# Transformer block: RMSNorm, attention, RWKV-7 mixing, PEER experts, final norm

A Trainium2 kernel in Tile, and a series of changes to it. Each change is traced through the code, then its result is given.

`products` streams the input-projection weights in halves, splits each into `hi` and `lo` parts, and accumulates three TensorE products per slice in PSUM. Each group of three results starts an `rwkv` or `attn` generator. `step_all` advances the oldest live generators one segment, up to their next `yield`, between slices of the main stream, while `e` and `m` tokens limit how many occupy each phase. Tiles come from tagged slots in SBUF pools and single or paired PSUM banks, so data edges and slot waits order the engines. Afterwards `output` applies `w_out`, the product-key scores choose 16 experts per head, gates are scattered into `gate_d`, and a dense pass over all experts plus a final norm writes `out`.

## The inputs

The reference program's inputs, by name, type and shape:

~~~text
x: float32 [1, 256, 2048]
norm1_g: float32 [1, 2048]
w_in: float32 [1, 2048, 6592]
rwkv_mu: float32 [1, 3520]
rwkv_w0: float32 [1, 1024]
rwkv_w2: float32 [1, 96, 1024]
rwkv_a0: float32 [1, 1024]
rwkv_a2: float32 [1, 96, 1024]
rwkv_g2: float32 [1, 256, 1024]
rwkv_k_k: float32 [1, 1024]
rwkv_k_a: float32 [1, 1024]
rwkv_r_k: float32 [1, 16, 64]
rwkv_ln_g: float32 [1, 1024]
rwkv_ln_b: float32 [1, 1024]
w_out: float32 [1, 2048, 2048]
norm2_g: float32 [1, 2048]
peer_wq: float32 [1, 2048, 2048]
peer_sub_keys: float32 [1, 8, 2, 128, 128]
peer_u: float32 [1, 16384, 2048]
peer_v: float32 [1, 16384, 2048]
final_g: float32 [2048]
~~~

## The kernel

This version passes the check below.

~~~python
import math
from contextlib import ExitStack
import numpy as np
import concourse.bass as bass
import concourse.tile as tile
from concourse import mybir
from concourse._compat import with_exitstack
F32 = mybir.dt.float32
F32R = mybir.dt.float32r
BF16 = mybir.dt.bfloat16
I32 = mybir.dt.int32
U32 = mybir.dt.uint32
AF = mybir.ActivationFunctionType
ALU = mybir.AluOpType
AX = mybir.AxisListType
PSUM = bass.MemoryType.PSUM
DRAM = bass.MemoryType.DRAM
P = 128
S = 256
D = 2048
KT = D // P
HK = KT // 2
AH = 8
RJ = 8
CH = 64
NC = S // CH
LOR = 96
EPS = 1e-6
GN_EPS = 64 * 1e-5
CDEC = math.exp(-0.5)
NKEY = 128
TOPK = 16
NEXP = NKEY * NKEY
BIG = -1e30
C_N1, C_N2, C_NF = 0, 16, 32
C_MR, C_MK, C_MV, C_MW, C_MA, C_MG = 48, 56, 64, 72, 73, 74
C_W0, C_A0, C_KK, C_KA, C_RK, C_LG, C_LB = 76, 84, 92, 100, 108, 116, 124
NCOL = 132
K_ID, K_BO, K_ONE = 0, 128, 256
K_MSK = 384
K_LV = K_MSK + 320
K_M1T = K_LV + 6 * 128
K_HM = K_M1T + 128
K_RS = K_HM + 128
K_AL = K_RS + NC * (CH + 1)
K_IO = K_AL + 512
K_T = K_IO + 16
NK = K_T + 2
def consts():
    c = np.zeros((P, NK), np.float32)
    p = np.arange(P)
    c[:, K_ID:K_ID + P] = np.eye(P)
    c[:, K_BO:K_BO + P] = (p[:, None] // 64 == p[None] // 64)
    c[:, K_ONE:K_ONE + P] = 1.0
    same = p[:, None] // 64 == p[None] // 64
    c[:, K_MSK:K_MSK + P] = same & (p[:, None] < p[None])
    c[:, K_MSK + P:K_MSK + 192] = (p[:, None] % 64) <= np.arange(64)[None]
    c[:, K_MSK + 192:K_MSK + 256] = (p[:, None] % 64) < np.arange(64)[None]
    c[:, K_MSK + 256:K_MSK + 320] = (p[:, None] % 64) <= np.arange(64)[None]
    for i in range(6):
        n = 1 << i
        lv = (p[:, None] // (2 * n) == p[None] // (2 * n)) & (p[:, None] % (2 * n) >= n) & (p[None] % (2 * n) < n)
        c[:, K_LV + i * P:K_LV + (i + 1) * P] = lv
        if i == 0:
            c[:, K_M1T:K_M1T + P] = lv.T
    c[:, K_HM:K_HM + P] = (p[:, None] // 64 == np.arange(P)[None] // 64)
    rs = np.ones((P, NC, CH + 1), np.float32)
    rs[:, :, 0] = 0
    c[:, K_RS:K_RS + NC * (CH + 1)] = rs.reshape(P, -1)
    for t in range(2):
        q = p + t * P
        dist = q[:, None] - np.arange(S)[None]
        c[:, K_AL + t * S:K_AL + (t + 1) * S] = np.where(dist >= 0, -dist, BIG)
    c[:, K_IO:K_IO + 16] = np.arange(16)[None]
    c[:, K_T] = p
    c[:, K_T + 1] = p + P
    return c
def col128(a):
    return np.asarray(a).reshape(-1, P).T
def blocks(w, width):
    n = w.shape[1] // width
    return np.ascontiguousarray(w.reshape(2, HK, P, n, width).transpose(3, 0, 2, 1, 4))
def pack(x, norm1_g, w_in, rwkv_mu, rwkv_w0, rwkv_w2, rwkv_a0, rwkv_a2, rwkv_g2,
         rwkv_k_k, rwkv_k_a, rwkv_r_k, rwkv_ln_g, rwkv_ln_b, w_out, norm2_g,
         peer_wq, peer_sub_keys, peer_u, peer_v, final_g):
    A = lambda a: np.asarray(a)
    w = A(w_in)[0]
    o = 3 * 1024
    mu = A(rwkv_mu)[0]
    cols = np.zeros((P, NCOL), np.float32)
    cols[:, C_N1:C_N1 + 16] = col128(A(norm1_g)[0])
    cols[:, C_N2:C_N2 + 16] = col128(A(norm2_g)[0])
    cols[:, C_MR:C_MR + 24] = col128(mu[:3072])
    cols[:LOR, C_MW] = mu[3072:3072 + LOR]
    cols[:LOR, C_MA] = mu[3072 + LOR:3072 + 2 * LOR]
    cols[:, C_MG:C_MG + 2] = col128(mu[3072 + 2 * LOR:])
    for c, a in ((C_W0, rwkv_w0), (C_A0, rwkv_a0), (C_KK, rwkv_k_k), (C_KA, rwkv_k_a),
                 (C_RK, rwkv_r_k), (C_LG, rwkv_ln_g), (C_LB, rwkv_ln_b)):
        cols[:, c:c + 8] = col128(A(a)[0])
    rw = w[:, o:o + 3072]
    u = A(peer_u)[0]
    return {
        "x": np.ascontiguousarray(A(x)[0].reshape(S, KT, P).transpose(2, 1, 0)),
        "cols": cols,
        "consts": consts(),
        "w_lora": blocks(w[:, o + 3072:o + 3072 + 2 * LOR], LOR),
        "w_gate": blocks(w[:, o + 3072 + 2 * LOR:], P),
        "w_rkv": blocks(np.ascontiguousarray(rw.reshape(D, 3, RJ, P).transpose(0, 2, 1, 3)).reshape(D, -1), P),
        "w_qkv": blocks(np.ascontiguousarray(w[:, :o].reshape(D, 3, AH, P).transpose(0, 2, 1, 3)).reshape(D, -1), P),
        "w2": np.ascontiguousarray(A(rwkv_w2)[0]),
        "a2": np.ascontiguousarray(A(rwkv_a2)[0]),
        "g2": np.ascontiguousarray(A(rwkv_g2)[0].reshape(2, P, 1024).transpose(1, 0, 2)),
        "x_rows": np.ascontiguousarray(A(x)[0]),
        "final_g": np.ascontiguousarray(A(final_g)),
        "w_out": np.ascontiguousarray(A(w_out)[0].reshape(KT // 2, 2, P, 4, 512).transpose(3, 0, 2, 1, 4)),
        "wq": blocks(A(peer_wq)[0], P),
        "sk": np.ascontiguousarray(A(peer_sub_keys)[0].transpose(3, 0, 1, 2).reshape(P, 16, NKEY)),
        "u": np.ascontiguousarray(u.reshape(NKEY, NKEY, 2, HK, P).transpose(1, 2, 4, 3, 0)),
        "v": np.ascontiguousarray(A(peer_v)[0].reshape(NKEY, NKEY, D)),
    }
_INS = ["x", "cols", "consts", "w_lora", "w_gate", "w_rkv", "w_qkv", "w2", "a2", "g2",
        "x_rows", "final_g", "w_out", "wq", "sk", "u", "v"]
@with_exitstack
def block_kernel(ctx: ExitStack, tc: tile.TileContext, x, cols, consts, w_lora, w_gate, w_rkv, w_qkv,
                 w2, a2, g2, x_rows, final_g, w_out, wq, sk, u, v, out, dbg=None, stage=9):
    nc = tc.nc
    dbg = dbg or {}
    T = S
    SYNC = mybir.DependencyInfo(mybir.DependencyClass.Sync, mybir.DependencyReason.DATA)
    cp = ctx.enter_context(tc.tile_pool(name="cp", bufs=1))
    dp = ctx.enter_context(tc.tile_pool(name="dp", bufs=1, space=DRAM))
    raws = ctx.enter_context(tc.tile_pool(name="raws", bufs=3))
    spl = ctx.enter_context(tc.tile_pool(name="spl", bufs=2))
    mp = ctx.enter_context(tc.tile_pool(name="mp", bufs=1))
    gate_d = dp.tile([NEXP * T, 1], F32, name="gate_d")
    h_d = dp.tile([S, D], F32, name="h_d")
    def cc(base, j=0):
        return cs[:, base + j:base + j + 1]
    halves = []
    for i in range(2):
        halves += [(w_lora[m, i].rearrange("p k c -> p (k c)"), HK * LOR) for m in range(2)]
    for w, n in ((w_gate, 2), (w_rkv, 3 * RJ), (w_qkv, 3 * AH)):
        halves += [(w[m, i].rearrange("p k c -> p (k c)"), HK * P) for m in range(n) for i in range(2)]
    KP = (4, 5, 6, 7, 0, 1, 2, 3)
    halves += [(w_out[m, i].rearrange("p k c -> p (k c)"), 1024) for m in range(4) for i in KP]
    if stage >= 3:
        halves += [(wq[m, i].rearrange("p k c -> p (k c)"), HK * P) for m in range(KT) for i in range(2)]
        halves += [(u[m, i].rearrange("p k c -> p (k c)"), HK * P) for m in range(NKEY) for i in range(2)]
        halves += [(v[:, m, i * 1024:(i + 1) * 1024], HK * P) for m in range(NKEY) for i in range(2)]
    state = {"next": 0, "ready": [], "pools": [spl]}
    def prefetch():
        if state["next"] >= len(halves):
            return
        src, n = halves[state["next"]]
        state["next"] += 1
        raw = raws.tile([P, HK * P], F32, tag="raw", name="raw")
        nc.sync.dma_start(raw[:, :n], src)
        pool = state["pools"][state["next"] % len(state["pools"])]
        if isinstance(pool, tuple):
            hi, lo = pool
        else:
            hi = pool.tile([P, HK * P], F32R, tag="whi", name="whi")
            lo = pool.tile([P, HK * P], F32R, tag="wlo", name="wlo")
        nc.scalar.activation(hi[:, :n], raw[:, :n], AF.Copy)
        state["dve"] = nc.vector.tensor_tensor(lo[:, :n], raw[:, :n], hi[:, :n].bitcast(F32), op=ALU.subtract)
        state["ready"].append((hi, lo))
    def half():
        while len(state["ready"]) < 2 and state["next"] < len(halves):
            prefetch()
        return state["ready"].pop(0)
    def gemm_half(ps, width, xh, xl, kts, first, last):
        hi, lo = half()
        for k, kt in enumerate(kts):
            a, b = hi[:, k * width:(k + 1) * width], lo[:, k * width:(k + 1) * width]
            nc.tensor.matmul(ps, a, xh(kt), start=first and k == 0, stop=False)
            nc.tensor.matmul(ps, a, xl(kt), start=False, stop=False)
            nc.tensor.matmul(ps, b, xh(kt), start=False, stop=last and k == HK - 1)
            if k % 4 == 3:
                yield
    def together(pss, width, xh, xl):
        for i in range(2):
            for ps in pss:
                yield from gemm_half(ps, width, xh, xl, range(i * HK, (i + 1) * HK), i == 0, i == 1)
    def gemm(ps, width, xh, xl):
        for i in range(2):
            yield from gemm_half(ps, width, xh, xl, range(i * HK, (i + 1) * HK), i == 0, i == 1)
    def split(hi, lo, src):
        nc.scalar.activation(hi, src, AF.Copy)
        nc.vector.tensor_tensor(lo, src, hi.bitcast(F32), op=ALU.subtract)
    def split_scaled(hi, lo, src, col):
        nc.scalar.activation(hi, src, AF.Copy, scale=col)
        nc.vector.scalar_tensor_tensor(lo, src, col, hi.bitcast(F32), op0=ALU.mult, op1=ALU.subtract)
    TW = NC * (CH + 1)
    XB = 2
    RING = {"x": 4, "e": 12, "n": 6, "r": 3, "k": 3, "v": 3, "y": 2, "b": 2}
    def tmp(name, ring="e"):
        return w1.tile([P, TW], F32, tag="t" + ring, bufs=RING[ring], name=name)
    eps_t = cp.tile([P, 1], F32, name="eps_t")
    nc.vector.memset(eps_t, EPS)
    warm1 = cp.tile([P, 1], F32, name="warm1")
    nc.scalar.activation(warm1, eps_t, AF.Sqrt)
    cs = cp.tile([P, NCOL], F32, name="cs")
    nc.sync.dma_start(cs, cols)
    xT = mp.tile([P, KT, S], F32, tag="mh", name="xT")
    ml = mp.tile([P, KT, S], F32R, tag="ml", name="ml")
    spare = [tuple(ml[:, 8 * i + 4 * q:8 * i + 4 * q + 4, :].rearrange("p k s -> p (k s)") for q in range(2)) for i in range(2)]
    state["pools"] = [spl, spl] + spare
    for q in range(8):
        nc.sync.dma_start(xT[:, 2 * q:2 * q + 2, :], x[:, 2 * q:2 * q + 2, :])
        if q in (0, 3, 7):
            prefetch()
    kb = cp.tile([P, 384], F32, name="kb")
    ident, bones, ones = kb[:, 0:128], kb[:, 128:256], kb[:, 256:384]
    xps = ExitStack()
    xp = xps.enter_context(tc.tile_pool(name="xp", bufs=1))
    ph1 = ExitStack()
    p1 = ph1.enter_context(tc.tile_pool(name="p1", bufs=1))
    w1 = ph1.enter_context(tc.tile_pool(name="w1", bufs=1))
    pps = ExitStack()
    pp = pps.enter_context(tc.tile_pool(name="pp", bufs=1, space=PSUM))
    BANKS = {"gm": 2, "mm": 1, "pw": 1, "px": 1, "pc": 1, "ch": 2}
    def bank(tag, shape=None):
        return pp.tile(shape or [P, S], F32, tag=tag, bufs=BANKS[tag], name="ps_" + tag)
    xh = xp.tile([P, KT, S], F32R, tag="xh", name="xh")
    xl = xp.tile([P, KT, S], F32R, tag="xl", name="xl")
    xhk, xlk = (lambda kt: xh[:, kt, :]), (lambda kt: xl[:, kt, :])
    rstd1 = p1.tile([P, S], F32, name="rstd1")
    for kt in range(KT):
        split_scaled(xh[:, kt, :], xl[:, kt, :], xT[:, kt, :], cc(C_N1, kt))
    def spread(dst, sums, make):
        ps = bank("mm")
        for t in range(2):
            r_ = make([P, 2])
            nc.vector.tensor_reduce(r_[:, 0:1], sums[t], axis=AX.X, op=ALU.add)
            nc.scalar.activation(r_[:, 0:1], r_[:, 0:1], AF.Sqrt, scale=1.0 / D, bias=eps_t)
            nc.vector.reciprocal(r_[:, 1:2], r_[:, 0:1])
            dg = make([P, P])
            nc.vector.tensor_scalar(dg, ident, r_[:, 1:2], None, op0=ALU.mult)
            yield
            nc.tensor.matmul(ps[:, t * P:(t + 1) * P], ones, dg, start=(t == 0), stop=(t == 1), skip_group_check=True)
        nc.scalar.activation(dst, ps, AF.Copy)
    for kt in range(KT):
        sq = rstd1 if kt == 0 else tmp("sq1")[:, :S]
        nc.gpsimd.tensor_tensor(sq, xT[:, kt, :], xT[:, kt, :], op=ALU.mult)
        if kt:
            nc.gpsimd.tensor_tensor(rstd1, rstd1, sq, op=ALU.add)
    def first_norm():
        ps = bank("mm")
        nc.tensor.matmul(ps, ones, rstd1, start=True, stop=True)
        sd1 = tmp("sd1", "x")[:, :S]
        nc.scalar.activation(sd1, ps, AF.Sqrt, scale=1.0 / D, bias=eps_t)
        nc.vector.reciprocal(rstd1, sd1)
    mh = mp.tile([P, KT, S], F32R, tag="mh", name="mh")
    kr = p1.tile([P, NK - 384], F32, name="kr")
    def kc(base, n):
        return kr[:, base - 384:base - 384 + n]
    bo64 = p1.tile([P, P], F32, name="bo64")
    gneps = p1.tile([P, 1], F32, name="gneps")
    nc.vector.memset(gneps, GN_EPS)
    lor = p1.tile([P, 4, S], F32, name="lor")
    zt = p1.tile([P, 256], F32, name="zt")
    nc.gpsimd.memset(zt, 0.0)
    wms = [p1.tile([P, NC, P], F32, name=f"wm{i}") for i in range(1, 6)]
    for w in wms:
        nc.gpsimd.memset(w, 0.0)
    W = lambda name, shape, bufs=1: w1.tile(shape, F32, tag=name, bufs=bufs, name=name)
    def c4(t):
        return t.rearrange("p (c t) -> p c t", c=NC)
    mska = kc(K_MSK, 128).rearrange("p (h t) -> p h t", h=2).unsqueeze(1).to_broadcast([P, 2, 2, CH])
    mskr = kc(K_MSK + 128, 192).unsqueeze(1).to_broadcast([P, 2, 192])
    hm = kc(K_HM, 128).rearrange("p (h t) -> p h t", h=2)
    hm4 = hm.unsqueeze(1).to_broadcast([P, NC, 2, CH])
    hm2 = lambda t: t.unsqueeze(1).to_broadcast([P, 2, CH])
    idb = ident.unsqueeze(1).to_broadcast([P, NC, 128])
    def bd(dst, src):
        nc.gpsimd.tensor_tensor(dst.rearrange("p c (h t) -> p c h t", h=2),
                                src.unsqueeze(2).to_broadcast([P, NC, 2, CH]), hm4, op=ALU.mult)
    def mixed(ps, width, mucol, dst):
        ext = tmp("ext", "x")[:, :S + 1]
        nc.gpsimd.memset(ext[:width, 0:1], 0.0)
        nc.vector.tensor_tensor(ext[:width, 1:], ps[:width], rstd1[:width], op=ALU.mult)
        df = tmp("df", "x")[:, :S]
        nc.gpsimd.tensor_tensor(df[:width], ext[:width, :S], ext[:width, 1:], op=ALU.subtract)
        nc.vector.scalar_tensor_tensor(dst, df[:width], mucol[:width], ext[:width, 1:], op0=ALU.mult, op1=ALU.add)
    def rwkv(j, r, k, vv):
        cols_j = slice(j * P, (j + 1) * P)
        while tokens["e"] < 1:
            yield
        tokens["e"] -= 1
        l2 = W("l2", [P, 2, P], 2)
        nc.gpsimd.dma_start(l2[:LOR, 0, :], w2[:, cols_j])
        nc.gpsimd.dma_start(l2[:LOR, 1, :], a2[:, cols_j])
        ps = bank("mm")
        nc.tensor.matmul(ps, l2[:LOR, 0, :], lor[:LOR, 0, :], start=True, stop=True)
        sg = tmp("sg").rearrange("p (c t) -> p c t", c=NC)
        nc.gpsimd.memset(sg[:, :, 0:1], 0.0)
        nc.scalar.activation(sg[:, :, 1:], c4(ps), AF.Sigmoid, bias=cc(C_W0, j))
        yield
        ps = bank("mm")
        nc.tensor.matmul(ps, l2[:LOR, 1, :], lor[:LOR, 1, :], start=True, stop=True)
        a = tmp("a")[:, :S]
        nc.scalar.activation(a, ps, AF.Sigmoid, bias=cc(C_A0, j))
        sq = tmp("sq")[:, :S]
        nc.scalar.activation(sq, k, AF.Square, scale=cc(C_KK, j))
        yield
        cum = tmp("cum").rearrange("p (c t) -> p c t", c=NC)
        nc.vector.tensor_tensor_scan(cum.rearrange("p c t -> p (c t)"), kc(K_RS, TW),
                                     sg.rearrange("p c t -> p (c t)"), 0.0, op0=ALU.mult, op1=ALU.add)
        md = W("md", [P, NC, 1], 3)
        nc.vector.tensor_copy(md, cum[:, :, 32:33])
        xm = tmp("xm").rearrange("p (c t) -> p c t", c=NC)
        nc.vector.tensor_tensor(xm, cum, md.to_broadcast([P, NC, CH + 1]), op=ALU.subtract)
        fs = W("fs", [P, NC - 1, 1], 3)
        nc.vector.tensor_tensor(fs, xm[:, 0:NC - 1, CH:CH + 1], md[:, 1:NC], op=ALU.add)
        ps = bank("mm")
        nc.tensor.matmul(ps, bones, sq, start=True, stop=True)
        pf = tmp("pf").rearrange("p (c t) -> p c t", c=NC)
        nc.scalar.activation(pf, xm, AF.Exp, scale=-CDEC)
        pi = c4(tmp("pi")[:, :S])
        nc.scalar.activation(pi, xm[:, :, 1:], AF.Exp, scale=CDEC)
        fc = W("fc", [P, NC - 1, 1], 3)
        nc.scalar.activation(fc, fs, AF.Exp, scale=-CDEC)
        nr = tmp("nr")[:, :S]
        nc.scalar.activation(nr, ps, AF.Sqrt)
        yield
        am = tmp("am")[:, :S]
        nc.vector.tensor_scalar(am, a, 1.0, cc(C_KA, j), op0=ALU.subtract, op1=ALU.mult)
        k2 = tmp("k2")[:, :S]
        nc.vector.scalar_tensor_tensor(k2, am, 1.0, k, op0=ALU.add, op1=ALU.mult)
        while tokens["m"] < 1:
            yield
        tokens["m"] -= 1
        ar = W("ar", [P, NC, 128], 2)
        nc.vector.tensor_tensor(ar[:, :, CH:], c4(r), pf[:, :, 1:], op=ALU.mult)
        kt_ = c4(tmp("kt_")[:, :S])
        nc.vector.tensor_tensor(kt_, c4(k2), pi, op=ALU.mult)
        kbd = W("B", [P, NC, 128], 6)
        bd(kbd, kt_)
        yield
        nc.vector.tensor_scalar(nr, nr, 1e-12, None, op0=ALU.max)
        rn = tmp("rn")[:, :S]
        nc.vector.reciprocal(rn, nr)
        kk = tmp("kk")[:, :S]
        nc.vector.scalar_tensor_tensor(kk, k, cc(C_KK, j), rn, op0=ALU.mult, op1=ALU.mult)
        al = ar[:, :, 0:CH]
        nc.vector.tensor_tensor(al, c4(kk), pf[:, :, 0:CH], op=ALU.mult)
        yield
        kb_ = tmp("kb_")[:, :S]
        nc.vector.tensor_tensor(kb_, kk, a, op=ALU.mult)
        nb = c4(tmp("nb")[:, :S])
        nc.vector.scalar_tensor_tensor(nb, c4(kb_), -1.0, pi, op0=ALU.mult, op1=ALU.mult)
        nbd = W("B", [P, NC, 128], 6)
        bd(nbd, nb)
        vbd = W("B", [P, NC, 128], 6)
        bd(vbd, c4(vv))
        rk = tmp("rk")[:, :S]
        nc.vector.scalar_tensor_tensor(rk, r, cc(C_RK, j), k2, op0=ALU.mult, op1=ALU.mult)
        yield
        ps = bank("mm")
        nc.tensor.matmul(ps, bones, rk, start=True, stop=True)
        bon = tmp("bon", "b")[:, :S]
        nc.vector.tensor_tensor(bon, vv, ps, op=ALU.mult)
        tokens["e"] += 1
        yield
        M = W("M", [P, NC, 320], 2)
        for q in range(0, NC, 2):
            pc = bank("pc", [P, 4, 128])
            for c in range(2):
                for i, src in enumerate((nbd, kbd)):
                    nc.tensor.matmul(pc[:, 2 * c + i, :], src[:, q + c, :], ar[:, q + c, :],
                                     start=c + i == 0, stop=c + i == 2, skip_group_check=True)
            pc2 = pc.rearrange("p (c i) n -> p c (i n)", c=2)
            nc.vector.tensor_tensor(M[:, q:q + 2, 0:128].rearrange("p a (h t) -> p a h t", h=2),
                                    pc2[:, :, 0:CH].unsqueeze(2).to_broadcast([P, 2, 2, CH]), mska, op=ALU.mult)
            nc.vector.tensor_tensor(M[:, q:q + 2, 128:320], pc2[:, :, CH:], mskr, op=ALU.mult)
            yield
        XT = W("XT", [P, NC, 128], 2)
        lv = lambda i: kc(K_LV + i * 128, 128)
        nc.vector.tensor_tensor(XT, M[:, :, 0:128], kc(K_M1T, 128).unsqueeze(1).to_broadcast([P, NC, 128]),
                                op=ALU.mult)
        nc.vector.tensor_tensor(XT, XT, idb, op=ALU.add)
        yield
        tm = [nbd, kbd, vbd]
        for i, src in enumerate((nbd, kbd, vbd)):
            pt = bank("pc", [P, NC, 128])
            for c in range(NC):
                nc.tensor.transpose(pt[:, c, :], src[:, c, :], ident)
            nc.scalar.activation(src, pt, AF.Copy)
            yield
        for i in range(1, 6):
            n = 1 << i
            nblk = P // (2 * n)
            lo_ = lambda t: t.rearrange("p c (b z i) -> p c b z i", z=2, i=n)[:, :, :, 0, :]
            hi_ = lambda t: t.rearrange("p c (b z i) -> p c b z i", z=2, i=n)[:, :, :, 1, :]
            o4 = lambda t: t.rearrange("p c (b i) -> p c b i", i=n)
            wm = wms[i - 1]
            X = W("X", [P, NC, 128], XB)
            nc.vector.transpose(X.rearrange("p c s -> p (c s)"), XT.rearrange("p c s -> p (c s)"))
            pw = bank("pw", [P, NC, CH])
            for c in range(NC):
                nc.tensor.matmul(o4(pw)[:, c], M[:, c, 0:128], lo_(X)[:, c], start=(c == 0), stop=(c == NC - 1),
                                 skip_group_check=True)
            nc.vector.tensor_tensor(lo_(wm), o4(pw), lo_(lv(i).unsqueeze(1)).to_broadcast([P, NC, nblk, n]), op=ALU.mult)
            yield
            px = bank("px", [P, NC, CH])
            for c in range(NC):
                nc.tensor.matmul(o4(px)[:, c], wm[:, c, :], hi_(XT)[:, c], start=(c == 0), stop=(c == NC - 1),
                                 skip_group_check=True)
            nc.vector.tensor_tensor(hi_(XT), hi_(XT), o4(px), op=ALU.add)
            yield
        y = tmp("y", "y")[:, :S]
        Z = None
        for c in range(NC):
            pr = bank("ch", [P, 128])
            if Z is not None:
                nc.tensor.matmul(pr, Z, ar[:, c, :], start=True, stop=False)
            nc.tensor.matmul(pr, tm[2][:, c, :], M[:, c, 192:320], start=Z is None, stop=True)
            rb = W("rb", [P, 2, CH], 3)
            nc.vector.tensor_tensor(rb, hm2(pr[:, 0:CH]), hm, op=ALU.mult)
            yc = y[:, c * CH:(c + 1) * CH]
            nc.scalar.activation(yc, pr[:, CH:], AF.Copy)
            yield
            pt = bank("ch", [P, 128])
            nc.tensor.transpose(pt, rb.rearrange("p h t -> p (h t)"), ident)
            r0 = W("r0", [P, 128], 3)
            nc.scalar.activation(r0, pt, AF.Copy)
            yield
            sa_p = bank("ch", [P, 128])
            nc.tensor.matmul(sa_p, XT[:, c, :], r0, start=True, stop=True)
            sa = W("sa", [P, 128], 3)
            nc.scalar.activation(sa, sa_p, AF.Copy)
            yield
            if c < NC - 1:
                pz = bank("ch", [P, 128])
                nc.tensor.matmul(pz, tm[1][:, c, :], tm[2][:, c, :], start=True, stop=False)
                nc.tensor.matmul(pz, tm[0][:, c, :], sa, start=False, stop=True)
                f = fc[:, c, :]
                Zn = W("Z", [P, 128], 3)
                if Z is None:
                    nc.vector.tensor_scalar(Zn, pz, f, None, op0=ALU.mult)
                else:
                    zf = W("zf", [P, 128], 3)
                    nc.scalar.activation(zf, Z, AF.Copy, scale=f)
                    nc.vector.scalar_tensor_tensor(Zn, pz, f, zf, op0=ALU.mult, op1=ALU.add)
                Z = Zn
            py = bank("ch", [P, 128])[:, 0:CH]
            nc.tensor.matmul(py, sa, M[:, c, 128:192], start=True, stop=True)
            nc.vector.tensor_tensor(yc, yc, py, op=ALU.add)
            yield
        ps = bank("mm")
        nc.tensor.matmul(ps, bo64, y, start=True, stop=True)
        dy = tmp("dy", "n")[:, :S]
        nc.vector.tensor_tensor(dy, y, ps, op=ALU.subtract)
        gg = W("gg", [P, 2, P], 2)
        nc.gpsimd.dma_start(gg, g2[:, :, cols_j])
        d2 = tmp("d2", "n")[:, :S]
        nc.scalar.activation(d2, dy, AF.Square)
        yield
        ps = bank("mm")
        nc.tensor.matmul(ps, bo64, d2, start=True, stop=True)
        sd = tmp("sd", "n")[:, :S]
        nc.scalar.activation(sd, ps, AF.Sqrt, bias=gneps)
        ri = tmp("ri", "n")[:, :S]
        nc.vector.reciprocal(ri, sd)
        nc.vector.tensor_tensor(dy, dy, ri, op=ALU.mult)
        o = tmp("o", "n")[:, :S]
        nc.scalar.activation(o, dy, AF.Identity, scale=cc(C_LG, j), bias=cc(C_LB, j))
        yield
        nc.vector.tensor_tensor(o, o, bon, op=ALU.add)
        ps = bank("mm")
        nc.tensor.matmul(ps, gg[:, 0, :], lor[:, 2, :], start=True, stop=False)
        nc.tensor.matmul(ps, gg[:, 1, :], lor[:, 3, :], start=False, stop=True)
        og = tmp("og", "n")[:, :S]
        nc.vector.tensor_tensor(og, o, ps, op=ALU.mult)
        split(mh[:, 8 + j, :], ml[:, 8 + j, :], og)
        if "rw" in dbg:
            nc.sync.dma_start(dbg["rw"][:, j, :], og)
        tokens["m"] += 1
        yield
    def attn(h, qkv):
        scale = P ** -0.5
        slope = 2.0 ** (-(h + 1.0))
        while tokens["m"] < 1:
            yield
        tokens["m"] -= 1
        R = W("M", [P, NC, 320], 2).rearrange("p a b -> p (a b)")
        pT = R[:, 0:512].rearrange("p (a q) -> p a q", a=2)
        vt = R[:, 512:768].rearrange("p (a b) -> p a b", a=2)
        z, e = R[:, 768:1024], R[:, 1024:1280]
        pv = bank("pc", [P, 2, P])
        for i in range(2):
            nc.tensor.transpose(pv[:, i, :], qkv[2][:, i * P:(i + 1) * P], ident)
        nc.scalar.activation(vt, pv, AF.Copy)
        yield
        for t in range(2):
            n = (t + 1) * P
            ps = bank("ch")
            nc.tensor.matmul(ps[:, :n], qkv[0][:, t * P:(t + 1) * P], qkv[1][:, :n], start=True, stop=True)
            nc.vector.scalar_tensor_tensor(z[:, :n], kc(K_AL + t * S, n), slope / scale, ps[:, :n],
                                           op0=ALU.mult, op1=ALU.add)
            mx = W("mx", [P, 1], 3)
            nc.vector.tensor_reduce(mx, z[:, :n], axis=AX.X, op=ALU.max)
            nm = W("nm", [P, 1], 3)
            nc.vector.tensor_scalar(nm, mx, -scale, None, op0=ALU.mult)
            sm = W("sm", [P, 1], 3)
            nc.scalar.activation(e[:, :n], z[:, :n], AF.Exp, scale=scale, bias=nm, accum_out=sm)
            yield
            ri = W("ari", [P, 1], 3)
            nc.vector.reciprocal(ri, sm)
            nc.vector.tensor_scalar(e[:, :n], e[:, :n], ri, None, op0=ALU.mult)
            yield
            pe = bank("pc", [P, 2, P])
            for i in range(t + 1):
                nc.tensor.transpose(pe[:, i, :], e[:, i * P:(i + 1) * P], ident)
            nc.scalar.activation(pT[:, 0:t + 1, t * P:(t + 1) * P], pe[:, 0:t + 1, :], AF.Copy)
        yield
        po = bank("mm")
        nc.tensor.matmul(po, vt[:, 0, :], pT[:, 0, :], start=True, stop=False)
        nc.tensor.matmul(po[:, P:], vt[:, 1, :], pT[:, 1, P:], start=False, stop=True)
        split(mh[:, h, :], ml[:, h, :], po)
        if "at" in dbg:
            at = tmp("at", "n")[:, :S]
            nc.scalar.activation(at, po, AF.Copy)
            nc.sync.dma_start(dbg["at"][:, h, :], at)
        tokens["m"] += 1
        yield
    live = []
    tokens = {"e": 2, "m": 2}
    gv = gate_d.rearrange("(p f) o -> p (f o)", p=P)
    nz = 16
    zero = []
    def products():
        pss = [bank(b, [P, S]) for b in ("pw", "px")]
        for n, _ in enumerate(together([ps[:LOR] for ps in pss], LOR, xhk, xlk)):
            if n == 4:
                nc.sync.dma_start(kb, consts[:, 0:384])
            yield
        nc.sync.dma_start(kr, consts[:, 384:])
        nc.vector.tensor_scalar(bo64, bones, 1.0 / 64, None, op0=ALU.mult)
        psg = [bank("ch", [P, S]) for _ in range(2)]
        yield from gemm(psg[0], P, xhk, xlk)
        for n, _ in enumerate(gemm(psg[1], P, xhk, xlk)):
            if n == 1:
                first_norm()
                for i in range(2):
                    mixed(pss[i], LOR, cc(C_MW, i), lor[:LOR, i, :])
                mixed(psg[0], P, cc(C_MG, 0), lor[:, 2, :])
            yield
        mixed(psg[1], P, cc(C_MG, 1), lor[:, 3, :])
        state["pools"] = [spl, spl, spare[0]]
        for j in range(RJ):
            while len(live) > 4:
                step_all()
            got = []
            for i, mu in enumerate((C_MR, C_MK, C_MV)):
                ps = bank("gm")
                yield from gemm(ps, P, xhk, xlk)
                dst = tmp("rkv"[i], "rkv"[i])[:, :S]
                mixed(ps, P, cc(mu, j), dst)
                if j == 0 and i == 0:
                    nc.scalar.activation(lor[:, 2:4, :], lor[:, 2:4, :], AF.Sigmoid)
                    nc.scalar.activation(lor[:LOR, 0, :], lor[:LOR, 0, :], AF.Tanh)
                got.append(dst)
            live.append(rwkv(j, *got))
            for q in range(2):
                i = 2 * j + q
                wz = NKEY * T // nz
                zero.append(nc.sync.dma_start(gv[:, i * wz:(i + 1) * wz].rearrange("p (a f) -> p a f", f=256),
                                              zt.unsqueeze(1).to_broadcast([P, wz // 256, 256])))
        state["pools"] = [spl]
        for h in range(AH):
            while len(live) > 4:
                step_all()
            got = []
            for i in range(3):
                ps = bank("gm")
                yield from gemm(ps, P, xhk, xlk)
                dst = tmp("qkv"[i] + "a", "rkv"[i])[:, :S]
                nc.vector.tensor_tensor(dst, ps, rstd1, op=ALU.mult)
                got.append(dst)
            live.append(attn(h, got))
    def step_all(most=3):
        for g in list(live[:most]):
            if next(g, 0) == 0:
                live.remove(g)
    def deal(main):
        for _ in main:
            step_all()
    deal(products())
    def output():
        for m in range(4):
            pss = [bank("gm" if m % 2 == 0 else ("pw", "px")[t], [P, 512]) for t in range(2)]
            for n, kp in enumerate(KP):
                if m == 0 and n == 4:
                    yield "attention"
                hi, lo = half()
                for q in range(2):
                    kt = 2 * kp + q
                    for t in range(2):
                        ts_ = slice(t * P, (t + 1) * P)
                        first, last = n == 0 and q == 0, n == 7 and q == 1
                        wh, wl = hi[:, q * 512:(q + 1) * 512], lo[:, q * 512:(q + 1) * 512]
                        nc.tensor.matmul(pss[t], mh[:, kt, ts_], wh, start=first, stop=False)
                        nc.tensor.matmul(pss[t], mh[:, kt, ts_], wl, start=False, stop=False)
                        nc.tensor.matmul(pss[t], ml[:, kt, ts_], wh, start=False, stop=last)
                    yield
            yield m, pss
    while any(g.__name__ == "rwkv" for g in live):
        step_all()
    outs = output()
    for got in outs:
        if got == "attention":
            break
        step_all()
    while live:
        step_all()
    ph1.close()
    xps.close()
    if stage < 2:
        pps.close()
        return
    ap_ = ctx.enter_context(tc.tile_pool(name="ap", bufs=16))
    spl3 = ctx.enter_context(tc.tile_pool(name="spl3", bufs=1))
    state["pools"] = [spl, spl, spl3]
    sps = ExitStack()
    sp = sps.enter_context(tc.tile_pool(name="sp", bufs=1))
    BW = 8 * S
    def big(name, dt=F32, shape=None):
        t = ap_.tile([P, BW], dt, tag="A", name=name)
        if shape is None:
            return t
        n = shape[0] * shape[1]
        return t[:, :n].rearrange("p (a b) -> p a b", a=shape[0])
    def chunked(name, n, width, dt=F32):
        per = BW // width
        tiles = [big(f"{name}{i}", dt, (min(per, n - i * per), width)) for i in range(-(-n // per))]
        return lambda k: tiles[k // per][:, k % per, :]
    def small(name, dt=F32):
        return sp.tile([P, S], dt, tag="s", bufs=4, name=name)
    ht = [big(f"h{t}") for t in range(2)]
    for t in range(2):
        nc.sync.dma_start(ht[t], x_rows[t * P:(t + 1) * P, :])
    hg = chunked("hg", KT, S)
    yhk, ylk = chunked("yh", KT, S, F32R), chunked("yl", KT, S, F32R)
    jk = big("jk")
    ssq = sp.tile([P, 2, 4], F32, name="ssq")
    def turned(m):
        for kk in range(4 * m, 4 * m + 4):
            ps = bank("mm")
            for t in range(2):
                nc.tensor.transpose(ps[:, t * P:(t + 1) * P], ht[t][:, kk * P:(kk + 1) * P], ident)
            nc.scalar.activation(hg(kk), ps, AF.Copy, scale=cc(C_N2, kk))
            split(yhk(kk), ylk(kk), hg(kk))
            yield
    for got in outs:
        if got is None:
            step_all()
            continue
        m, pss = got
        cs_ = slice(m * 512, (m + 1) * 512)
        for t in range(2):
            nc.vector.tensor_tensor(ht[t][:, cs_], ht[t][:, cs_], pss[t], op=ALU.add)
            nc.scalar.activation(jk[:, t * 512:(t + 1) * 512], ht[t][:, cs_], AF.Square, accum_out=ssq[:, t, m:m + 1])
            nc.gpsimd.dma_start(h_d[t * P:(t + 1) * P, cs_], ht[t][:, cs_])
        live.append(turned(m))
    while live:
        step_all()
    if "h" in dbg:
        for t in range(2):
            nc.sync.dma_start(dbg["h"][t], ht[t])
    if stage < 3:
        sps.close()
        pps.close()
        return
    rstd2 = sp.tile([P, S], F32, name="rstd2")
    live.append(spread(rstd2, [ssq[:, t, :] for t in range(2)], lambda sh: small("sp2")[:, :sh[1]]))
    kio = sp.tile([P, 18], F32, name="kio")
    nc.sync.dma_start(kio, consts[:, K_IO:K_IO + 18])
    nh = mp.tile([P, KT, S], F32R, tag="mh", name="nh")
    nl = mp.tile([P, KT, S], F32R, tag="ml", name="nl")
    nhk, nlk = (lambda kt: nh[:, kt, 0:T]), (lambda kt: nl[:, kt, 0:T])
    sck = [chunked(f"sc{t}", 16, NKEY) for t in range(2)]
    def scores(b, ps):
        skb = sp.tile([P, NKEY], F32, tag="skb", bufs=2, name="skb")
        nc.gpsimd.dma_start(skb, sk[:, b, :])
        qt = small("qt")
        nc.vector.tensor_tensor(qt, ps, rstd2, op=ALU.mult)
        xn = small("xn")
        nc.vector.tensor_tensor(xn, hg(b), rstd2, op=ALU.mult)
        split(nh[:, b, :], nl[:, b, :], xn)
        yield
        ps = bank("pc", [P, 2, NKEY])
        for t in range(2):
            nc.tensor.matmul(ps[:, t, :], qt[:, t * P:(t + 1) * P], skb, start=(t == 0),
                             stop=(t == 1), skip_group_check=True)
        for t in range(2):
            nc.scalar.activation(sck[t](b), ps[:, t, :], AF.Copy)
        yield
    def queries():
        for b in range(16):
            ps = bank("gm")
            yield from gemm(ps, P, yhk, ylk)
            live.append(scores(b, ps))
    deal(queries())
    while live:
        step_all()
    if "s" in dbg:
        for t in range(2):
            for b in range(16):
                nc.sync.dma_start(dbg["s"][t][:, b, :], sck[t](b))
    def top16(vals, idx, src, scratch):
        nc.vector.max(out=vals[:, 0:8], in_=src)
        nc.vector.max_index(out=idx[:, 0:8], in_max=vals[:, 0:8], in_values=src)
        nc.vector.match_replace(out=scratch, in_to_replace=vals[:, 0:8], in_values=src, imm_value=-3.0e38)
        nc.vector.max(out=vals[:, 8:16], in_=scratch)
        nc.vector.max_index(out=idx[:, 8:16], in_max=vals[:, 8:16], in_values=scratch)
    chosen = {}
    b4 = [P, 4, 16, 16]
    def choose(t):
        tk = big("topk")
        sv = tk[:, 0:256].rearrange("p (a k) -> p a k", a=16)
        si = tk[:, 256:512].bitcast(U32).rearrange("p (a k) -> p a k", a=16)
        sif = tk[:, 512:768].rearrange("p (a k) -> p a k", a=16)
        m = lambda i: tk[:, 768 + i * P:768 + (i + 1) * P].rearrange("p (h k) -> p h k", h=8)
        best, bi, e, kx, kf, iz = m(0), m(1).bitcast(U32), m(2), m(3).bitcast(U32), m(4), m(5)
        iz1 = m(6)
        for b in range(16):
            scr = small("scr")
            top16(sv[:, b, :], si[:, b, :], sck[t](b), scr[:, :NKEY])
            yield
        nc.vector.tensor_copy(sif, si)
        sv4 = sv.rearrange("p (h z) k -> p h z k", z=2)
        sif4 = sif.rearrange("p (h z) k -> p h z k", z=2)
        oh = big("oh")[:, 0:1024].rearrange("p (h s k) -> p h s k", h=4, s=16)
        for h in range(0, 8, 4):
            nc.vector.tensor_tensor(oh, sv4[:, h:h + 4, 0, :].unsqueeze(3).to_broadcast(b4),
                                    sv4[:, h:h + 4, 1, :].unsqueeze(2).to_broadcast(b4), op=ALU.add)
            yield
            for q in range(4):
                scr = small("scr")
                top16(best[:, h + q, :], bi[:, h + q, :], oh[:, q].rearrange("p a b -> p (a b)"), scr)
                yield
        nc.vector.tensor_tensor(e, best, best[:, :, 0:1].to_broadcast([P, 8, 16]), op=ALU.subtract)
        nc.scalar.activation(e, e, AF.Exp)
        sm = sp.tile([P, 8, 1], F32, tag="sm", bufs=2, name="sm")
        nc.vector.tensor_reduce(sm, e, axis=AX.X, op=ALU.add)
        nc.vector.reciprocal(sm, sm)
        gt = sp.tile([P, 8, 16], F32, tag="gt", bufs=2, name="gt")
        nc.vector.tensor_tensor(gt, e, sm.to_broadcast([P, 8, 16]), op=ALU.mult)
        yield
        for z, dst in ((1, iz), (0, iz1)):
            if z == 0:
                nc.vector.tensor_scalar(kx, bi, 4, None, op0=ALU.logical_shift_right)
            else:
                nc.vector.tensor_scalar(kx, bi, 15, None, op0=ALU.bitwise_and)
            nc.vector.tensor_copy(kf, kx)
            for h in range(0, 8, 4):
                hs = slice(h, h + 4)
                nc.vector.tensor_tensor(oh, kf[:, hs].unsqueeze(3).to_broadcast(b4),
                                        kio[:, 0:16].unsqueeze(1).unsqueeze(1).to_broadcast(b4), op=ALU.is_equal)
                yield
                nc.vector.tensor_tensor(oh, oh, sif4[:, hs, z, :].unsqueeze(2).to_broadcast(b4), op=ALU.mult)
                yield
                nc.vector.tensor_reduce(dst[:, hs], oh, axis=AX.X, op=ALU.add)
        ix = sp.tile([P, 8, 16], I32, tag="ix", bufs=2, name="ix")
        nc.vector.tensor_scalar(kf, iz, float(NKEY * T), kio[:, 16 + t:17 + t], op0=ALU.mult, op1=ALU.add)
        nc.vector.scalar_tensor_tensor(kf, iz1, float(T), kf, op0=ALU.mult, op1=ALU.add)
        nc.vector.tensor_copy(ix, kf)
        chosen[t] = (ix, gt)
        yield
    done = []
    def scatter():
        for t in (1, 0):
            while t not in chosen:
                yield False
            ix, gt = chosen[t]
            n = min(P, T - t * P)
            prev = []
            for h in range(8):
                cur = []
                for k in range(16):
                    s_ = nc.gpsimd.indirect_dma_start(
                        out=gate_d, out_offset=bass.IndirectOffsetOnAxis(ap=ix[:n, h, k:k + 1], axis=0),
                        in_=gt[:n, h, k:k + 1], in_offset=None, compute_op=ALU.add)
                    for z_ in done:
                        if z_ not in prev:
                            tc.declare_no_dep(s_.ins, z_.ins, reason="other places")
                    for z_ in prev:
                        tc.add_manual_dep(s_.ins, z_.ins.name, SYNC, reason="same places")
                    if h == 0:
                        for z_ in zero:
                            tc.add_manual_dep(s_.ins, z_.ins.name, SYNC, reason="zeros first")
                    cur.append(s_)
                    done.append(s_)
                    yield True
                prev = cur
    def choices():
        for t in (1, 0):
            yield from choose(t)
    As = []
    def hidden():
        for i2 in range(NKEY):
            if i2 % 8 == 0:
                As.append(big(f"A{i2 // 8}").rearrange("p (e t) -> p e t", e=8))
            ps = bank("gm")
            yield from gemm(ps[:, :T], P, nhk, nlk)
            state["gelu"] = nc.scalar.activation(As[-1][:, i2 % 8, 0:T], ps[:, :T], AF.Gelu)
    pick, sca = choices(), scatter()
    for n, _ in enumerate(hidden()):
        if n % 3 == 2:
            next(pick, 0)
        next(sca, 0)
    for _ in pick:
        pass
    for _ in sca:
        pass
    sps.close()
    GB = 1
    with ExitStack() as es:
        gp = es.enter_context(tc.tile_pool(name="gp", bufs=2))
        acc = [None] * 8
        for b, tag in zip((0, 1, 4, 5, 2, 3, 6, 7), ("mm", "pw", "px", "pc", "ch", "ch", "gm", "gm")):
            acc[b] = bank(tag, [P, 512])
        gts = {}
        warm = gp.tile([P, 1], F32, name="warm")
        gf = mp.tile([P, D], F32, tag="ml", name="gf")
        nc.gpsimd.dma_start(gf, final_g.rearrange("(o d) -> o d", o=1).to_broadcast([P, D]))
        u_end = state["dve"]
        def gated(i2):
            if i2 % GB == 0:
                g_ = gp.tile([P, GB, T], F32, tag="gtile", bufs=3, name="gtile")
                rd = nc.gpsimd.dma_start(g_, gate_d[i2 * NKEY * T:(i2 + GB) * NKEY * T].rearrange(
                    "(e p t) o -> p e (t o)", p=P, e=GB))
                if i2 < 2 * GB:
                    for s_ in done:
                        tc.add_manual_dep(rd.ins, s_.ins.name, SYNC, reason="gates")
                gts[0] = g_
            at = gp.tile([P, T], F32, tag="at", name="at")
            nc.gpsimd.tensor_tensor(at, As[i2 // 8][:, i2 % 8, 0:T], gts[0][:, i2 % GB, :], op=ALU.mult)
            ah = gp.tile([P, T], F32R, tag="ah", name="ah")
            al_ = gp.tile([P, T], F32R, tag="al_", name="al_")
            if i2 < 2:
                with tc.issue_after(state["gelu"].ins), tc.issue_after(u_end.ins):
                    split(ah, al_, at)
            else:
                split(ah, al_, at)
            return ah, al_
        nxt = gated(0)
        for i2 in range(NKEY):
            ah, al_ = nxt
            if i2 + 1 < NKEY:
                nxt = gated(i2 + 1)
            if i2 == 8:
                with tc.issue_after(state["gelu"].ins):
                    nc.scalar.activation(warm, eps_t, AF.Sqrt)
            first, end = i2 == 0, i2 == NKEY - 1
            got = {}
            for i, t in ((0, 0), (1, 0), (0, 1), (1, 1)) if end else ((0, 0), (0, 1), (1, 0), (1, 1)):
                if i not in got:
                    got[i] = half()
                hi, lo = got[i]
                ts_ = slice(t * P, (t + 1) * P)
                for q in range(2):
                    ps = acc[t * 4 + i * 2 + q]
                    vh, vl = hi[:, q * 512:(q + 1) * 512], lo[:, q * 512:(q + 1) * 512]
                    nc.tensor.matmul(ps, ah[:, ts_], vh, start=first, stop=False)
                    nc.tensor.matmul(ps, ah[:, ts_], vl, start=False, stop=False)
                    nc.tensor.matmul(ps, al_[:, ts_], vh, start=False, stop=end)
        yr = mp.tile([P, 2, D], F32, tag="mh", name="yr")
        nc.sync.dma_start(yr, h_d.rearrange("(t p) d -> p t d", p=P))
        ss3 = gp.tile([P, 2, 4], F32, bufs=1, name="ss3")
        zs = [big(f"z{t}") for t in range(2)]
        def last(t):
            r3 = gp.tile([P, 2], F32, tag="r3", name="r3")
            nc.vector.tensor_reduce(r3[:, 0:1], ss3[:, t, :], axis=AX.X, op=ALU.add)
            nc.scalar.activation(r3[:, 0:1], r3[:, 0:1], AF.Sqrt, scale=1.0 / D, bias=eps_t)
            nc.vector.reciprocal(r3[:, 1:2], r3[:, 0:1])
            for m in (0, 2, 1, 3):
                sl = slice(m * 512, (m + 1) * 512)
                if m < 2:
                    nc.scalar.activation(yr[:, t, sl], zs[t][:, sl], AF.Copy, scale=r3[:, 1:2])
                else:
                    nc.vector.tensor_scalar(yr[:, t, sl], zs[t][:, sl], r3[:, 1:2], None, op0=ALU.mult)
                nc.sync.dma_start(out[t * P:(t + 1) * P, sl], yr[:, t, sl])
        def times_g(t, m, eng):
            sl = slice(m * 512, (m + 1) * 512)
            eng.tensor_tensor(zs[t][:, sl], yr[:, t, sl], gf[:, sl], op=ALU.mult)
        for t in range(2):
            for m in range(4):
                yc = yr[:, t, m * 512:(m + 1) * 512]
                nc.vector.tensor_tensor(yc, yc, acc[t * 4 + m], op=ALU.add)
                sq = big("sq3")[:, :512]
                nc.scalar.activation(sq, yc, AF.Square, accum_out=ss3[:, t, m:m + 1])
                if m < 3:
                    times_g(t, m, nc.vector if m == 1 else nc.gpsimd)
            times_g(t, 3, nc.vector)
            if "h2" in dbg:
                nc.sync.dma_start(dbg["h2"][t], yr[:, t, :])
            last(t)
    pps.close()
def kernel(**inputs):
    import concourse.bacc as _bacc
    import concourse.tile as _tile
    from concourse.bass_utils import run_bass_kernel_spmd as _run
    packed = pack(**inputs)
    nc = _bacc.Bacc("TRN2", target_bir_lowering=False, num_devices=1)
    arrays, args = {}, []
    for name in _INS:
        a = packed[name]
        arrays[f"in_{name}_dram"] = a
        args.append(nc.dram_tensor(f"in_{name}_dram", a.shape, mybir.dt.from_np(a.dtype), kind="ExternalInput").ap())
    out = nc.dram_tensor("out_0_dram", (S, D), F32, kind="ExternalOutput").ap()
    with _tile.TileContext(nc) as tc:
        block_kernel(tc, *args, out)
    r = _run(nc, [arrays], core_ids=[0])
    o = np.asarray(r.results[0]["out_0_dram"])
    return o.reshape(1, S, D)
~~~

## The check

Each version is built for the chip and then run in the instruction-level simulator with its race detector on. The run must end, and the outputs must be finite and agree with the reference within bounds. A version can fail by a data race (a PSUM bank conflict among them), a semaphore race, a deadlock, NaN or inf, wrong values, a read of memory that it has not written, or a refusal by the build. The simulator fills memory that was never written with NaN and refuses most reads of bytes that still belong to an earlier tile. Tile gives a tile its slot at its first write; tiles of one tag take their slots in the order in which the code first writes them, while other ready work may be reordered; a deadlock over slots is found when the kernel is built.

## Change 1, to the kernel above

~~~diff
--- before.py
+++ after.py
@@ -174,7 +174,7 @@
             a, b = hi[:, k * width:(k + 1) * width], lo[:, k * width:(k + 1) * width]
             nc.tensor.matmul(ps, a, xh(kt), start=first and k == 0, stop=False)
             nc.tensor.matmul(ps, a, xl(kt), start=False, stop=False)
-            nc.tensor.matmul(ps, b, xh(kt), start=False, stop=last and k == HK - 1)
+            state["mm"] = nc.tensor.matmul(ps, b, xh(kt), start=False, stop=last and k == HK - 1)
             if k % 4 == 3:
                 yield
     def together(pss, width, xh, xl):
@@ -246,7 +246,8 @@
             nc.gpsimd.tensor_tensor(rstd1, rstd1, sq, op=ALU.add)
     def first_norm():
         ps = bank("mm")
-        nc.tensor.matmul(ps, ones, rstd1, start=True, stop=True)
+        with tc.issue_after(state["mm"].ins):
+            nc.tensor.matmul(ps, ones, rstd1, start=True, stop=True)
         sd1 = tmp("sd1", "x")[:, :S]
         nc.scalar.activation(sd1, ps, AF.Sqrt, scale=1.0 / D, bias=eps_t)
         nc.vector.reciprocal(rstd1, sd1)
@@ -579,7 +580,7 @@
                 nc.vector.tensor_tensor(dst, ps, rstd1, op=ALU.mult)
                 got.append(dst)
             live.append(attn(h, got))
-    def step_all(most=3):
+    def step_all(most=4):
         for g in list(live[:most]):
             if next(g, 0) == 0:
                 live.remove(g)
~~~

The change records the latest `gemm_half` matmul in `state["mm"]`, places the `ones` matmul of `first_norm` behind it, and lets `step_all` advance four generators instead of three. Two things are to be checked: whether the matmul held in `state["mm"]` can issue without anything `first_norm` produces, and whether the `w1` rings and PSUM banks still free their slots in code order with four generators advancing.

`first_norm` runs at `n == 1` of the `psg[1]` gemm, so `state["mm"]` is then the `k == 7` matmul of that gemm's first half. It reads `lo` and `xh`, which come from the weights, `xT` and `cc(C_N1, kt)`, and it writes a `ch` bank. Neither `rstd1`, `sd1` nor the `mm` bank feeds it, so the new edge points only backward in the code.

Every PSUM tile of `rwkv` and `attn` is written and last read between two yields, so a paused generator holds no bank. Two `e` tokens bound ring `e`: five tiles at a yield, six inside a segment, eleven of 12. Two `m` tokens bound `M`, `ar`, `XT`, `y` and `bon` to two slots and `B` to six. When a new `r`, `k` or `v` is written, the two oldest of four live generators have finished with theirs, so three slots suffice.

`fc` is written before the `m` token, so a fourth can meet three slots. It waits for an older generator's `Zn` at `c == 2`, the last reader of `fc`, and holds only its `fs`, which no older generator needs. The wait ends.

Verdict: it passes the check.

Result: the version passed the check.

## Change 2, to the kernel above

~~~diff
--- before.py
+++ after.py
@@ -411,7 +411,7 @@
         y = tmp("y", "y")[:, :S]
         Z = None
         for c in range(NC):
-            pr = bank("ch", [P, 128])
+            pr = bank("px", [P, 128])
             if Z is not None:
                 nc.tensor.matmul(pr, Z, ar[:, c, :], start=True, stop=False)
             nc.tensor.matmul(pr, tm[2][:, c, :], M[:, c, 192:320], start=Z is None, stop=True)
~~~

The change takes `pr`, the first PSUM tile of each chunk step in `rwkv`, from the single `px` bank instead of the two `ch` banks. Two things are to be checked: whether both readers of `pr`, `rb` and `yc`, are written in the code before any later `px` tile's first write, and whether no holder of `px` in `products`, the level loop or `output` needs work queued behind `pr`.

`pr` is read by `nc.vector.tensor_tensor(rb, hm2(pr[:, 0:CH]), hm, op=ALU.mult)` and `nc.scalar.activation(yc, pr[:, CH:], AF.Copy)`. Both stand before the chunk step's first `yield`, so no other generator's line falls between the first write of `pr` and its last read. Its matmuls need `Z`, `ar`, `tm[2]` and `M`, all written by earlier lines. At 512 bytes per partition it fits the 2 KiB bank, and the first matmul of each chunk has `start` set.

`products` holds `px` for `pss[1]` across yields, but `mixed(pss[i], LOR, cc(C_MW, i), lor[:LOR, i, :])` reads it before the first `live.append(rwkv(j, *got))`. The level loop's `px` is read by the `hi_(XT)` addition before that segment's `yield`. `output` takes `px` for `m` 1 and 3, after the loop over `g.__name__ == "rwkv"` has emptied `live` of such generators, and `attn` never asks for it.

Only one `px` tile is therefore open at any line. Each slot wait looks back to earlier code, and no circle can form.

Verdict: it passes the check.

Result: the version passed the check.

## Change 3, to the kernel above

~~~diff
--- before.py
+++ after.py
@@ -402,7 +402,7 @@
                                  skip_group_check=True)
             nc.vector.tensor_tensor(lo_(wm), o4(pw), lo_(lv(i).unsqueeze(1)).to_broadcast([P, NC, nblk, n]), op=ALU.mult)
             yield
-            px = bank("px", [P, NC, CH])
+            px = bank("pw", [P, NC, CH])
             for c in range(NC):
                 nc.tensor.matmul(o4(px)[:, c], wm[:, c, :], hi_(XT)[:, c], start=(c == 0), stop=(c == NC - 1),
                                  skip_group_check=True)
~~~

The change takes the level loop's second product, `px`, from the single `pw` bank that its first product already uses. Two things are to be checked: whether the last read of `pw`, the masked write into `wm`, frees the bank without needing `px`, and whether the `hi_(XT)` update, the only reader of `px`, is written in the code before any generator's next `pw` tile.

The four matmuls into `pw` read `M` and `lo_(X)`, and the bank's last read is the masked write into `lo_(wm)`, which also reads `lv(i)`. None of these operands comes from the same level's `px`. The second product uses `wm[:, c, :]` as its stationary operand, so by data alone it follows that read. The first tile is drained before the `yield` between the two products, and another generator that takes `pw` there drains its own tile before yielding too.

`nc.vector.tensor_tensor(hi_(XT), hi_(XT), o4(px), op=ALU.add)` stands directly behind the second matmul loop, ahead of the next `yield`, so one `pw` tile is open at a time. `start=(c == 0)` clears the written-bits of the whole bank, as the Trainium skill's page "PSUM — Partial Sum Buffer" states. The earlier contents are dead by then, and the four matmuls fill separate 64-column ranges.

The holders in `products` and `output` stay apart: `mixed` reads `pss[0]` before any `rwkv` exists, and `output` takes `pw` after the last `rwkv` has left `live`. Every wait points backward.

Verdict: it passes the check.

Result: the version passed the check.

## Change 4, on top of change 1

~~~diff
--- before.py
+++ after.py
@@ -38,7 +38,7 @@
 NCOL = 132
 K_ID, K_BO, K_ONE = 0, 128, 256
 K_MSK = 384
-K_LV = K_MSK + 320
+K_LV = K_MSK + 192
 K_M1T = K_LV + 6 * 128
 K_HM = K_M1T + 128
 K_RS = K_HM + 128
~~~

The change moves `K_LV` 128 columns closer to `K_MSK`, so every later table in `consts` shifts down and `NK` shrinks by 128. Two things are to be checked: whether all 192 columns that `mskr` reads still hold the masks written at `K_MSK + 128` onward, and whether the shifted tables are read through `kr` and `kio` at the offsets where `consts()` writes them.

`consts()` writes 320 mask columns at `K_MSK`, and then the level loop writes `lv` from `K_LV`. With `K_LV = K_MSK + 192` the level `i == 0` table covers `K_MSK + 192` to `K_MSK + 319`. That replaces the strict mask and the second `<=` mask. `mskr` still reads `kc(K_MSK + 128, 192)`, so its first 64 columns are right and its last 128 are the level-0 table.

That table is 1 only where row `p` is odd and column `q` is `p - 1`. Row 1 keeps column 0 of the strict part, source time 1 into time 0; row 65 keeps column 0 of the last part, again time 1 into time 0. Each of the 64 kept entries is acausal, and every causal entry of `M[:, :, 192:320]` becomes zero. The `tm[2]` matmul into `pr` reads exactly these columns, and `rb` and `yc` carry the error into `mh[:, 8 + j, :]` and `out`.

The shifted tables are sound: `K_M1T`, `K_HM`, `K_RS`, `K_AL` and `K_IO` derive from `K_LV` in writer and readers alike. All values stay finite, but the RWKV half is wrong.

Verdict: it gives wrong values.

Result: the version gave wrong values.

~~~text
output 0 (1, 256, 2048): relative error 1.247e+00 (under 2e-2 is asked for); farthest at (0, 13, 177): 78.36442565917969 for -69.0171127319336
~~~

## Change 5, on top of change 1

~~~diff
--- before.py
+++ after.py
@@ -363,7 +363,7 @@
         nc.vector.tensor_tensor(bon, vv, ps, op=ALU.mult)
         tokens["e"] += 1
         yield
-        M = W("M", [P, NC, 320], 2)
+        M = W("M", [P, NC, 320], 3)
         for q in range(0, NC, 2):
             pc = bank("pc", [P, 4, 128])
             for c in range(2):
@@ -484,7 +484,7 @@
         while tokens["m"] < 1:
             yield
         tokens["m"] -= 1
-        R = W("M", [P, NC, 320], 2).rearrange("p a b -> p (a b)")
+        R = W("M", [P, NC, 320], 3).rearrange("p a b -> p (a b)")
         pT = R[:, 0:512].rearrange("p (a q) -> p a q", a=2)
         vt = R[:, 512:768].rearrange("p (a b) -> p a b", a=2)
         z, e = R[:, 768:1024], R[:, 1024:1280]
@@ -526,7 +526,7 @@
         tokens["m"] += 1
         yield
     live = []
-    tokens = {"e": 2, "m": 2}
+    tokens = {"e": 2, "m": 3}
     gv = gate_d.rearrange("(p f) o -> p (f o)", p=P)
     nz = 16
     zero = []
~~~

The change gives tag `M` three slots in `rwkv` and `attn` and raises the `m` tokens from two to three. Two things are to be checked: whether a third holder's `bon`, in the two-slot ring `b`, can be written without holding the one `mm` bank against an earlier generator, and whether `ar`, `XT` and `B`, sized for two holders, can serve three.

`products` makes 12 `step_all` calls per `j`, four per `gemm`. The third `rwkv` takes its first step beside the first's 25th, and with a third `m` token it does not pause before `bon`, its seventh step, beside the first's 31st. The first's `nc.tensor.matmul(ps, bo64, y, start=True, stop=True)` is in its 40th step, so that `mm` tile comes later in the code.

The third's `bones` by `rk` product takes the single `mm` slot. Its reader, `nc.vector.tensor_tensor(bon, vv, ps, op=ALU.mult)`, writes a third `bon`, and `"b": 2` is filled by the first two. The first `bon` is freed by `nc.vector.tensor_tensor(o, o, bon, op=ALU.add)`; `o` needs `dy`, and `dy` needs the `bo64` product in `mm`. The second's tail needs the same bank. `mm` waits for ring `b`, and ring `b` waits for `mm`.

`ar` and `XT` have two slots and `B` six, three per generator. The third's tiles wait for the first's chunks `c == 2` and `c == 3`, whose matmuls use `ch`, and `rk` reads none of them. Those waits lie outside the circle.

Verdict: it deadlocks.

Result: the version deadlocked.

~~~text
DeadlockException: Deadlock detected!
Tile gg_2873 (needed by I-2874, InstDMACopy from kernel.py::456) is waiting for a slot of tag 'gg' (without tag= or offset=, a tile's tag is its name) of pool 'w1' (bufs=2); all of that tag's slots are held by gg_1935, gg_2403.
Tile l2_2768 (needed by I-2769, InstDMACopy from kernel.py::292) is waiting for a slot of tag 'l2' (without tag= or offset=, a tile's tag is its name) of pool 'w1' (bufs=2); all of that tag's slots are held by l2_1826, l2_2296.
Tile bon_1610 (needed by I-1611, InstTensorTensor from kernel.py::363) is waiting for a slot of tag 'tb' of pool 'w1' (bufs=2); all of that tag's slots are held by bon_1194, bon_852.
Tile ps_mm_1829 (needed by I-1830, InstMatmult from kernel.py::295) is waiting for a slot of tag 'mm' of pool 'pp' (bufs=1); all of that tag's slots are held by ps_mm_1608.
[cut]
~~~

## Change 6, on top of change 1

~~~diff
--- before.py
+++ after.py
@@ -484,7 +484,7 @@
         while tokens["m"] < 1:
             yield
         tokens["m"] -= 1
-        R = W("M", [P, NC, 320], 2).rearrange("p a b -> p (a b)")
+        R = W("M", [P, NC, 2, 192], 2).rearrange("p a b c -> p (a b c)")
         pT = R[:, 0:512].rearrange("p (a q) -> p a q", a=2)
         vt = R[:, 512:768].rearrange("p (a b) -> p a b", a=2)
         z, e = R[:, 768:1024], R[:, 1024:1280]
@@ -580,7 +580,7 @@
                 nc.vector.tensor_tensor(dst, ps, rstd1, op=ALU.mult)
                 got.append(dst)
             live.append(attn(h, got))
-    def step_all(most=4):
+    def step_all(most=3):
         for g in list(live[:most]):
             if next(g, 0) == 0:
                 live.remove(g)
~~~

The change allocates the `M` tile of `attn` as `[P, NC, 2, 192]`, flattened into `R`, and returns `step_all` to three generators per call. Two things are to be checked: whether the slots of tag `M`, sized to the larger of its two shapes, fit in SBUF and serve both users, and whether `pT`, `vt`, `z` and `e` lie inside `R` without overlapping.

The `attn` shape has 4 × 2 × 192 = 1536 fp32 columns, 6144 bytes per partition, and the `rwkv` shape has 1280 columns, 5120 bytes. Both slots of tag `M` take the larger size, so the pool grows by 2048 bytes. The pools open then add up to about 203 KiB per partition, under the roughly 208 KiB that the Trainium skill's page "SBUF — State Buffer" calls usable. Both users take an `m` token before `W("M", ...)` and return it after their last read, so two tokens match two slots.

`R` is flattened to 1536 columns. `pT` takes 0 to 511, `vt` 512 to 767, `z` 768 to 1023 and `e` 1024 to 1279, so they are disjoint and inside `R`. Columns 1280 to 1535 are neither written nor read. `po` reads `pT[:, 0, :]` and `pT[:, 1, P:]`, which the two values of `t` fill.

With `most=3` a generator at index 2 or less only moves toward the front of `live`, so every token holder keeps being advanced. Neither `rwkv` nor `attn` holds a PSUM bank at a `yield`, and the tokens return.

Verdict: it passes the check.

Result: the version passed the check.
